# A change to a kernel

A Trainium2 kernel in raw Bass. Each change is traced through the code before it is run; then its result is given, and at the end why.

## The inputs

From the reference program:

~~~python
D_MODEL = 1024
BATCH = 1
SEQ = 256
DEPTH = 2
DEC_BATCH = 8
DEC_SEQ = 1
PAST_LEN = 1024
PAGE_SIZE = 128
BRANCH_W = D_MODEL // 2
HEAD_DIM = 64
ROPE_THETA = 500000.0
EPS = 1e-6
NEG = -1e30
FORCE = 1e9
Q_BLOCK = 128
HG_HEADS = 4
HG_K = BRANCH_W // HG_HEADS
HG_V = BRANCH_W // HG_HEADS
HG_CHUNK = 64
DSA_HEADS = BRANCH_W // HEAD_DIM
DSA_KV_HEADS = 2
IDX_HEADS = 8
IDX_DIM = 64
DSA_TOPK = 256
NSA_HEADS = BRANCH_W // HEAD_DIM
NSA_KV_HEADS = 2
CMP_BLOCK = 32
CMP_STRIDE = 16
CMP_HIDDEN = HEAD_DIM
SEL_BLOCK = 64
SEL_TOPN = 16
WINDOW = 512
DSA_KV_W = DSA_KV_HEADS * HEAD_DIM
NSA_KV_W = NSA_KV_HEADS * HEAD_DIM
IN_SPLITS = (
    HG_HEADS * HG_K, HG_HEADS * HG_K, HG_HEADS * HG_V, BRANCH_W,
    DSA_HEADS * HEAD_DIM, DSA_KV_W, DSA_KV_W, IDX_HEADS * IDX_DIM, IDX_DIM, IDX_HEADS, BRANCH_W,
    NSA_HEADS * HEAD_DIM, NSA_KV_W, NSA_KV_W, NSA_KV_W, NSA_KV_W, NSA_KV_W, NSA_KV_W, NSA_HEADS * 3, BRANCH_W,
    D_MODEL, D_MODEL, D_MODEL,
)
def setup_inputs(seed: int = 0) -> dict:
    key = jax.random.key(seed)
    ks = jax.random.split(key, 20)
    nrm = lambda k, shape, scale: scale * jax.random.normal(k, shape, jnp.float32)
    n_pages = PAST_LEN // PAGE_SIZE
    n_used = DEC_BATCH * n_pages
    n_phys = n_used + (n_used + 3) // 4
    page_table = jax.random.permutation(ks[2], n_phys)[:n_used].reshape(DEC_BATCH, n_pages).astype(jnp.int32)
    wc = min(WINDOW, PAST_LEN)
    return {
        'x_prompt': nrm(ks[0], (BATCH, SEQ, D_MODEL), 1.0),
        'x_sample': nrm(ks[1], (DEC_BATCH, DEC_SEQ, D_MODEL), 1.0),
        'cache_kv': nrm(ks[3], (DEPTH, n_phys, PAGE_SIZE, CACHE_W), 1.0),
        'page_table': page_table,
        'state_win': nrm(ks[4], (DEPTH, DEC_BATCH, wc, WIN_W), 1.0),
        'state_hgrn': nrm(ks[5], (DEPTH, DEC_BATCH, HG_HEADS, HG_K, HG_V), 0.3),
        'norm_g': 1.0 + nrm(ks[6], (DEPTH, D_MODEL), 0.02),
        'w_in': nrm(ks[7], (DEPTH, D_MODEL, IN_COLS), D_MODEL ** -0.5),
        'hgrn_lb_logits': nrm(ks[8], (DEPTH, HG_HEADS * HG_K), 0.5),
        'hgrn_onorm_g': 1.0 + nrm(ks[9], (DEPTH, HG_HEADS * HG_V), 0.02),
        'dsa_qk_norm_g': 1.0 + nrm(ks[10], (DEPTH, 2, HEAD_DIM), 0.02),
        'dsa_idx_k_norm_g': 1.0 + nrm(ks[11], (DEPTH, IDX_DIM), 0.02),
        'nsa_qk_norm_g': 1.0 + nrm(ks[12], (DEPTH, 4, HEAD_DIM), 0.02),
        'nsa_cmp_pe': nrm(ks[13], (DEPTH, 2, CMP_BLOCK, HEAD_DIM), 0.1),
        'nsa_cmp_w1': nrm(ks[14], (DEPTH, 2, CMP_BLOCK * HEAD_DIM, CMP_HIDDEN), (CMP_BLOCK * HEAD_DIM) ** -0.5),
        'nsa_cmp_b1': nrm(ks[15], (DEPTH, 2, CMP_HIDDEN), 0.01),
        'nsa_cmp_w2': nrm(ks[16], (DEPTH, 2, CMP_HIDDEN, HEAD_DIM), CMP_HIDDEN ** -0.5),
        'w_branch': nrm(ks[17], (DEPTH, 3, BRANCH_W, D_MODEL), BRANCH_W ** -0.5),
        'w_out': nrm(ks[18], (DEPTH, D_MODEL, D_MODEL), D_MODEL ** -0.5),
    }
def setup_inputs(seed=0):
    import zlib
    import numpy as np
    out = dict(_drawn_inputs(seed))
    spreads = {}
    factors = {'hgrn_onorm_g': 5.776,
     'dsa_qk_norm_g': 7.088,
     'dsa_idx_k_norm_g': 6.094,
     'nsa_qk_norm_g': 4.405,
     'nsa_cmp_pe': 5.228,
     'nsa_cmp_b1': 43.758}
    for name, (base, spread) in spreads.items():
        noise = np.random.default_rng([zlib.crc32(name.encode()), seed]).standard_normal(out[name].shape)
        drawn = base * np.exp(spread * noise) if base else spread * noise
        out[name] = jnp.asarray(drawn.astype(out[name].dtype))
    for name, factor in factors.items():
        out[name] = (out[name] * factor).astype(out[name].dtype)
    return out
~~~

## The kernel

This version passes the check below. Parts that the changes do not touch are left out, as marked.

~~~python
import numpy as np
import concourse.bass as bass
from concourse import mybir
from contextlib import ExitStack
F32 = mybir.dt.float32
I32 = mybir.dt.int32
ALU = mybir.AluOpType
ACT = mybir.ActivationFunctionType
AXX = mybir.AxisListType.X
D = 1024
LP = 256
NS = 8
LT = LP + NS
DEPTH = 2
# ... lines 15 to 18 left out
HD = 64
NH = 8
KD = D // 128
TOPK_P, TOPK_S = 64, 256
CB, CS = 32, 16
# ... lines 24 to 42 left out
NZ = 28
# ... lines 44 to 46 left out
SLABS = [
# ... lines 48 to 69 left out
FRONT = ["iq0", "iq1", "ikw", "rot iq", "dkv", "n1", "n2", "n3", "dq0", "ss k", "dq1", "rot k", "nq0", "ss dq", "nq1", "rot dq"]
# ... lines 71 to 78 left out
SLAB_OF = {s[0]: s for s in SLABS}
# ... lines 80 to 99 left out
JOB_AT, LAST_JOB, NJOB = {}, {}, 0
# ... lines 101 to 174 left out
def hybrid_step(nc, x_prompt, x_sample, cache_kv, page_table, state_win, state_hgrn, norm_g, w_in,
# ... lines 176 to 179 left out
    with ctx:
        def sb(name, shape, dt=F32):
            return ctx.enter_context(nc.sbuf_tensor(name, shape, dt))
        def sem(name):
            return ctx.enter_context(nc.semaphore(name))
        ctx.enter_context(nc.allow_non_contiguous_dma(reason="gains and biases of a few hundred elements"))
        cst = sb("cst", [128, NCONST])
        xT = sb("xT", [128, KD, LT])
        hT = sb("hT", [128, KD, LT])
        slab = sb("slab", [128, NSLOT, 2048])
        w1 = sb("w1", [128, 2, ST, 128])
        w2 = sb("w2", [HD, 3, 128])
# ... lines 192 to 205 left out
        gx = sb("gx", [128, KD])
        gains = sb("gains", [128, 7])
        small_row = sb("small_row", [128, 128])
        gains_row, norm_row = small_row[64:71, 0:HD], small_row[32:32 + KD, :]
        pe_row = small_row[0:CB, :].rearrange("p (a d) -> p a d", a=2)
        gho = sb("gho", [128, 4])
        peT = sb("peT", [128, 2, CB])
        b1 = sb("b1", [128, 2])
# ... lines 214 to 220 left out
        epsb = sb("epsb", [128, 1])
# ... lines 222 to 224 left out
        def at(off, *shape, rows=128):
            n = int(np.prod(shape))
            assert off + n <= ARENA, (off, shape)
            v = arena[0:rows, off:off + n]
            if len(shape) == 2:
                v = v.rearrange("p (a b) -> p a b", a=shape[0])
            if len(shape) == 3:
                v = v.rearrange("p (a b c) -> p a b c", a=shape[0], b=shape[1])
            if len(shape) == 4:
                v = v.rearrange("p (a b c d) -> p a b c d", a=shape[0], b=shape[1], c=shape[2])
            return v
        Z = at(0, NZ, LT)
# ... lines 237 to 257 left out
        S = at(14112, NS, 4, 128)
# ... lines 259 to 306 left out
        spill = nc.dram_tensor("spill", [2, 128, KD * LT], F32, kind="Internal").ap()
        idle = at(30400, LT)
# ... lines 309 to 314 stand in the diff
            return cst[0:rows, o:o + w]
        ident, head_ones, ones, rot = K("ident"), K("head_ones"), K("ones"), K("rot")
        lvl = K("levels").rearrange("p (l t) -> p l t", l=8).bitcast(I32)
        causal = K("causal")
        ps = ctx.enter_context(nc.psum_tensor("ps", [128, 8, 512], F32))
        all_steps = []
        class Steps:
            def __init__(self, name, steps, lead=0):
                self.sem, self.steps, self.done, self.lead = sem(name), list(steps), 0, lead
                self.n = len(self.steps)
                all_steps.append(self)
            def __call__(self, r, step):
                return r * self.n + (self.steps.index(step) + 1 + self.lead * self.n)
            def before(self, r, step):
                assert self.lead
                return r * self.n + (self.steps.index(step) + 1)
            def mark(self, step):
                assert self.steps[self.done % len(self.steps)] == step, (step, self.steps, self.done)
# ... lines 333 to 339 stand in the diff
        page_in = [[sem(f"page_in{i}{e}") for e in range(2)] for i in range(4)]
        win_in, rows_out, hg_out, hs_out, y_out, win_out = ([sem(f"win_in{i}") for i in range(2)], sem("rows_out"), sem("hg_out"), sem("hs_out"), sem("y_out"),
                                                    sem("win_out"))
        init_done, windows = sem("init_done"), sem("windows")
# ... lines 344 to 355 stand in the diff
        y_v = Steps("y_v", ["y 0", "y 1", "ys"])
        grp_a = Steps("grp_a", ["sq k", "rs k", "sq dq", "rs dq", "sq nq", "rs nq"])
# ... lines 358 to 410 left out
        seq_cols = slice(LP, LT)
# ... lines 412 to 462 left out
        def load_index_keys(engine, l, pair, pages):
            u = pair % 2
            engine.wait_ge(skey_p.sem, skey_p(l, f"T {pair - 2}") if pair >= 2 else skey_p.before(l, f"T {pair + 2}"))
# ... lines 466 to 470 left out
        def load_keys(engine, l, s, odd, pages):
            for k in range(4):
                u = s * 4 + k
                pg = page_rows(l, pages[s, 2 * k + odd])
                if s:
                    engine.wait_ge(pg_p.sem, pg_p(l, f"T {u - 4}"))
                    engine.wait_ge(pg_v.sem, pg_v(l, f"D {u - 4}"))
                engine.dma_start(kst[:, u % 4, odd, 0:128], pg[:, 0:128]).then_inc(page_in[u % 4][odd], 16)
                engine.dma_start(kst[:, u % 4, odd, 128:512], pg[:, 320:704]).then_inc(page_in[u % 4][odd], 16)
        def load_values(engine, l, s, odd, pages):
            for k in range(4):
                pg = page_rows(l, pages[s, 2 * k + odd])
                engine.dma_start(V[:, s, 2 * k + odd, :, :], key_and_selected(pg, 128)).then_inc(v_in[odd], 16)
        def first_keys(engine, l, odd, pages):
            engine.wait_ge(at_p.sem, at_p(l, "o 21"))
            load_keys(engine, l, 0, odd, pages)
            load_values(engine, l, 0, odd, pages)
# ... lines 488 to 512 stand in the diff
                    slot = SLOT_AT[name][0]
                    at_ = STREAM.index(name)
                    if l and at_ < NSLOT:
                        sp.wait_ge(ga_p.sem, ga_p(l - 1, LAST_USE[LAST_IN_SLOT[slot]]))
                    if at_ >= NSLOT:
# ... lines 518 to 520 left out
                        if old in SLAB_OF:
                            sp.wait_ge(proj_ready, l * NJOB + LAST_JOB[old])
# ... lines 523 to 552 left out
                for h in range(4):
                    sp.dma_start(S[:, :, h, :], state_hgrn[l1, :, h].rearrange("a s k v -> k (a s) v")).then_inc(S_in, 16)
                for name in GATES[3:] + STREAM[len(SLABS):len(SLABS) + 3]:
                    send(name)
                for kv in range(2):
                    for k in range(2):
                        sp.dma_start(w1[:, kv, :, k * HD:k * HD + HD],
                                     nsa_cmp_w1[l, kv].rearrange("(k t q) c -> k q t c", k=2, t=ST)[k]).then_inc(w1_in, 16)
# ... lines 561 to 591 left out
                for a in range(2):
                    sp.wait_ge(spill_out[a], l * 16 + 16)
# ... lines 594 to 600 stand in the diff
                sp.wait_ge(y_a.sem, y_a(0, f"y {t}"))
                sp.wait_ge(y_v.sem, y_v(0, f"y {t}"))
                for i in range(2):
                    sp.dma_start(y_prompt[0, i * 128:i * 128 + 128, t * 512:t * 512 + 512], xr[:, i, t * 512:t * 512 + 512]).then_inc(y_out, 16)
            sp.wait_ge(y_v.sem, y_v(0, "ys"))
            sp.dma_start(y_sample.rearrange("s o d -> s (o d)"), xsr).then_inc(y_out, 16)
            sp.wait_ge(y_out, 80)
        @block.gpsimd
        def _(pool):
            nc.gpsimd.memset(w2[:, :, :], 0.0)
# ... lines 611 to 614 left out
            pool.drain().then_inc(init_done, 1)
            pool.wait_ge(pages_in, 16)
            pages = page_numbers(pool, 1)
            for l in range(DEPTH):
                l1 = bass.ds(l, 1)
# ... lines 620 to 626 left out
                for t in range(2):
                    pool.dma_start(one(p_rows[l1, 0, t * 128:t * 128 + 128, :]), row[:, t, :]).then_inc(rows_out, 16)
                    pool.dma_start(one(p_win[l1, 0, t * 128:t * 128 + 128, :]), wrow[:, t, :]).then_inc(rows_out, 16)
                pool.dma_start(one(s_rows[l1, :, 0, :]), row[0:NS, 2, :]).then_inc(rows_out, 16)
                pool.dma_start(one(s_win[l1, :, WIN - 1, :]), wrow[0:NS, 2, :]).then_inc(rows_out, 16)
                pool.dma_start(s_win[l1, :, 0:WIN - 1, :].rearrange("a s w c -> (a s) w c"),
                               state_win[l1, :, 1:WIN, :].rearrange("a s w c -> (a s) w c")).then_inc(win_out, 16)
                pool.wait_ge(hg_a.sem, hg_a(l, "sfin"))
                pool.dma_start(p_hgrn[l1, 0].rearrange("a h k v -> k (a h) v"), cb[:, :, 0:128]).then_inc(hg_out, 16)
                pool.wait_ge(hg_v.sem, hg_v(l, "sn 1"))
                pool.dma_start(s_hgrn[l1].rearrange("a s h k v -> k (a s) h v"), S[:, :, :, :]).then_inc(hs_out, 16)
# ... lines 638 to 675 left out
            pool.wait_ge(rows_out, DEPTH * 96)
            pool.wait_ge(win_out, DEPTH * 16)
            pool.wait_ge(hg_out, DEPTH * 16)
            pool.wait_ge(hs_out, DEPTH * 16)
        def is_T(job):
            return job[0] not in "VS"
        @block.tensor
        def _(pe):
            mm = nc.tensor.matmul
            def keep_busy(bank, n):
                for _ in range(n):
                    mm(ps[:, bank, 0:LT], idle[:, 0:128], idle, start=True, stop=True)
            pe.wait_ge(idle_set, 1)
            keep_busy(5, 9)
# ... lines 690 to 712 stand in the diff
                    slot, use, dmas = SLOT_AT[name]
                    v = slab_view(name)
                    pe.wait_ge(slab_in[slot], (l * SLOT_DMAS[slot] + dmas) * 16)
                    jobs = SLAB_OF[name][2]
                    for j, job in enumerate(jobs):
# ... lines 718 to 729 stand in the diff
                        elif job[0] == "S":
                            heads = [slab_view(f"hi{i // 2}")[:, :, 128 * (i % 2):128 * (i % 2) + 128] for i in range(4)]
                            for k in range(KD):
                                for i in range(4):
                                    last = mm(ps[eight[i], n % 2, 0:128], hT[:, k, seq_cols], heads[i][:, k, :], start=(k == 0), stop=(k == KD - 1))
                            last.then_inc(proj_ready, 1)
                        else:
                            o, width = job[2], job[3]
# ... lines 738 to 741 left out
                            last.then_inc(proj_ready, 1)
                            if job[1] == "hv":
                                continue
                            pe.wait_ge(proj_free, l * NJOB + (n + 2))
# ... lines 746 to 748 left out
                            last.then_inc(proj_ready, 1)
                def group(step):
# ... lines 751 to 754 left out
                    if kind == "ss":
                        prev = {"k": "iq", "dq": "k", "nq": "dq"}[name]
                        pe.wait_ge(grp_a.sem, grp_a(l, f"sq {name}"))
# ... lines 758 to 760 left out
                        last.then_inc(grp_p.sem, grp_p.mark(f"ss {name}"))
                        return
# ... lines 763 to 770 stand in the diff
                for name in FRONT:
                    if name in SLAB_OF:
# ... lines 773 to 935 left out
                def outer(i):
                    for h in range(4):
                        last = mm(ps[:, (2, 3, 6, 7)[h], :], HK[eight[h], :], VD[eight[h], 4 * i:4 * i + 4, :], start=True, stop=True)
                    last.then_inc(hg_p.sem, hg_p.mark(f"kv {i}"))
# ... lines 940 to 942 left out
                nc.tensor.transpose(ps[:, 4, all4], od[all4], ident[all4, all4]).then_inc(hg_p.sem, hg_p.mark("odT"))
# ... lines 944 to 946 left out
                pe.wait_ge(hg_a.sem, hg_a(l, "sq"))
# ... lines 948 to 996 left out
                pe.wait_ge(w1_in, l * 64 + 64)
                for kv in range(2):
                    for t in range(ST):
                        last = mm(ps[:, kv, 0:2 * NPB + 2], w1[:, kv, t, :], XP[:, kv, t, :], start=(t == 0), stop=(t == ST - 1))
                    last.then_inc(cp_p.sem, cp_p.mark(f"h {kv}"))
# ... lines 1002 to 1007 stand in the diff
                pe.wait_ge(cp_a.sem, cp_a(l, "hid 1"))
                for g in range(2):
                    last = mm(ps[0:NCP, 5, g * HD:(g + 1) * HD], hidP[:, 1, g * NPB:g * NPB + NCP], w2[:, 2, 0:HD], start=True, stop=True)
# ... lines 1011 to 1013 left out
                for t in range(2):
                    for h in (0, 4, 1, 5, 2, 6, 3, 7):
                        r, j = halves[h // 4], h % 4
                        last = mm(ps[:, 4 + 2 * (h // 4) + t, j * NCP:j * NCP + NCP], Z[r, Z_NQ + j, t * 128:t * 128 + 128], ckP[r, 0:NCP], start=True, stop=True)
# ... lines 1018 to 1062 left out
                def compress(s, part):
# ... lines 1064 to 1067 left out
                    kv = part // 2
# ... lines 1069 to 1121 left out
                nc.tensor.transpose(ps[0:NCS, 4, 0:ROWS], sc4[0:ROWS, 0:NCS], ident[0:ROWS, 0:ROWS]).then_inc(dc_p.sem, dc_p.mark("t cmp"))
# ... lines 1123 to 1139 left out
                nc.tensor.transpose(ps[0:NS, 4, 384:448], dr[0:ROWS, 32:32 + NS], ident[0:ROWS, 0:ROWS]).then_inc(dc_p.sem, dc_p.mark("PT"))
# ... lines 1141 to 1161 left out
                pe.wait_ge(dc_v.sem, dc_v(l, "scaled"))
# ... lines 1163 to 1180 left out
                                last = mm(ps[:, d % 4, 0:LT], v[:, j, dd * 128:dd * 128 + 128], Y[:, a, j, :], start=(j == 0), stop=(j == 3))
                            last.then_inc(ga_p.sem, ga_p.mark(f"b {a} {d}"))
# ... lines 1183 to 1189 stand in the diff
                    last.then_inc(y_p.sem, y_p.mark(f"y {k}"))
# ... lines 1191 to 1197 stand in the diff
                    if ends and d >= 2:
# ... lines 1199 to 1211 stand in the diff
        IW_SCALE = NH ** -0.5 * HD ** -0.5
        taken = float(np.float32(TAKEN))
        @block.scalar
        def _(act):
            A = nc.scalar.activation
            def copy(out, in_, scale=1.0):
                return A(out, in_, ACT.Copy, scale=scale)
            def silu_gates(a):
                y = Y[:, a].rearrange("p a j t -> p (a j t)")
# ... lines 1221 to 1235 stand in the diff
                def evacuate(name, only=None):
                    for j, job in enumerate(SLAB_OF[name][2]):
                        if only not in (None, j):
                            continue
                        n = JOB_AT[name, j]
                        act.wait_ge(proj_ready, l * NJOB + (n + 1))
                        src = ps[0:min(job[3], 128), n % 2, 0:LT]
                        if job[0] == "F":
                            A(fT[:, job[1], :], src, ACT.Sigmoid)
                            A(kT[:, job[1], :], src, ACT.Sigmoid, scale=-1.0).then_inc(proj_free, 1)
                            continue
                        if job[0] == "S":
                            for i in range(4):
                                last = copy(HVs[eight[i], :], ps[eight[i], n % 2, 0:128])
                            last.then_inc(proj_free, 1)
                            continue
                        if name == "ikw":
# ... lines 1253 to 1256 left out
                            copy(Z[0:56, Z_IW, :], ps[HD:120, n % 2, 0:LT]).then_inc(proj_free, 1)
                            continue
                        if job[0] == "Y":
                            copy(Y[:, job[1] // 4, job[1] % 4, :], src).then_inc(proj_free, 1)
                            continue
                        if job[1] in SQUARES and job[0] == "T":
                            b, i, group = SQUARES[job[1]]
                            copy(Z[:, job[1], :], src)
                            A(SQ[b][:, i, :], src, ACT.Square).then_inc(proj_free, 1)
                            if job[1] == (Z_NWK if group == "k" else GROUPS[group][0] + 3):
                                act.drain().then_inc(grp_a.sem, grp_a.mark(f"sq {group}"))
                            continue
                        if job[0] == "T":
                            A(Z[0:job[3], job[1], :], src, ACT.Silu if name[:2] == "hq" else ACT.Copy).then_inc(proj_free, 1)
                            continue
                        dst = {"rows": row, "win": wrow, "hv": HV}[job[1]]
                        w, o = job[3], job[4]
                        copy(dst[:, 0:2, o:o + w], ps[:, n % 2, :].rearrange("p (t c) -> p t c", t=2)[:, :, 0:w]).then_inc(proj_free, 1)
                        if job[1] == "hv":
                            continue
                        act.wait_ge(proj_ready, l * NJOB + (n + 2))
                        copy(dst[0:NS, 2, o:o + w], ps[0:NS, (n + 1) % 2, 0:w]).then_inc(proj_free, 1)
                def roots(name):
                    n = GROUPS[name][1]
                    act.wait_ge(grp_p.sem, grp_p(l, f"ss {name}"))
# ... lines 1282 to 1288 stand in the diff
                        roots(name[3:])
                evacuate("hf0")
# ... lines 1291 to 1293 left out
                for t in range(3):
                    n = 128 if t < 2 else NS
                    b = 2 + 2 * t
                    copy(row[0:n, t, 0:448], ps[0:n, b, 0:448])
                    copy(row[0:n, t, 448:832], ps[0:n, b + 1, 0:384])
# ... lines 1299 to 1302 left out
                copy(iwP, ps[:, 2, 0:2 * NH].rearrange("p (t h) -> p t h", t=2), IW_SCALE).then_inc(pidx_a.sem, pidx_a.mark("iw"))
# ... lines 1304 to 1308 left out
                def relus(n):
# ... lines 1310 to 1312 left out
                    A(RL[:, n % 2, :], ps[:, 4 + n % 2, 0:384], ACT.Relu).then_inc(pidx_a.sem, pidx_a.mark(f"relu {n}"))
# ... lines 1314 to 1332 left out
                A(D_, fT[:, :, 0:LP], ACT.Ln).then_inc(hg_a.sem, hg_a.mark("ln"))
# ... lines 1334 to 1337 left out
                A(E_, E_, ACT.Exp).then_inc(hg_a.sem, hg_a.mark("e 0"))
                evacuate("hi1", 0)
                act.wait_ge(skey_p.sem, skey_p(l, "dot 3"))
                A(RI, ps[:, 6, :], ACT.Relu).then_inc(sidx_a.sem, sidx_a.mark("relu"))
# ... lines 1342 to 1344 left out
                def take(bank, func=ACT.Copy):
                    n = next(mixes)
                    act.wait_ge(mx_p.sem, mx_p(l, f"m {n}"))
                    A(mix_at[n], ps[:, bank, 0:LT], func).then_inc(mx_a.sem, mx_a.mark(f"m {n}"))
                for i in range(1, 9):
                    act.wait_ge(hg_v.sem, hg_v(l, f"d {i}"))
                    A(DE[i % 2], DE[i % 2], ACT.Exp).then_inc(hg_a.sem, hg_a.mark(f"e {i}"))
                    evacuate(*next(gates))
                act.wait_ge(hg_p.sem, hg_p(l, "a 7"))
                copy(AT[:, 2, :, :], ps[:, 6, :].rearrange("p (h t) -> p h t", h=4)).then_inc(hg_a.sem, hg_a.mark("far"))
# ... lines 1355 to 1361 left out
                copy(M_[:, 1, :].rearrange("p (b c) -> p b c", b=2), ps[:, 2:4, :]).then_inc(hg_a.sem, hg_a.mark("kfT"))
                act.wait_ge(hg_p.sem, hg_p(l, "kd"))
                copy(HK[all4], ps[all4, 5, 0:128]).then_inc(hg_a.sem, hg_a.mark("kd"))
                evacuate(*next(gates))
                act.wait_ge(hg_p.sem, hg_p(l, "sfin"))
                copy(cb[:, :, 0:128], ps[:, 4, :].rearrange("p (h v) -> p h v", h=4)).then_inc(hg_a.sem, hg_a.mark("sfin"))
# ... lines 1368 to 1371 left out
                copy(od[all4], ps[all4, 5, 128:256]).then_inc(hg_a.sem, hg_a.mark("od"))
                act.wait_ge(hg_p.sem, hg_p(l, "odT"))
                copy(HO[:, :, seq_cols], ps[:, 4, 0:128].rearrange("p (h s) -> p h s", h=4)[:, :, 0:NS]).then_inc(hg_a.sem, hg_a.mark("odT"))
                act.drain()
                A(HSQ, HO.rearrange("p h t -> p (h t)"), ACT.Square).then_inc(hg_a.sem, hg_a.mark("sq"))
# ... lines 1377 to 1380 left out
                A(hsq[:, 2, :], ps[:, 1, 0:352], ACT.Ln, scale=1.0 / 128, bias=epsb[:, :]).then_inc(hg_a.sem, hg_a.mark("ln ss"))
# ... lines 1382 to 1442 left out
                def shift(s):
                    act.wait_ge(dc_p.sem, dc_p(l, f"h {s}"))
                    copy(hbd, ps[HD:128, 6 + s % 2, 0:256].rearrange("p (x n) -> p x n", x=4)[:, :, 1:]).then_inc(dc_a.sem, dc_a.mark(f"hb {s}"))
                def hidden(s):
                    act.wait_ge(dc_v.sem, dc_v(l, f"sum {s}"))
# ... lines 1448 to 1450 left out
                def take_compressed(s):
                    act.wait_ge(dc_p.sem, dc_p(l, f"w {s}"))
                    copy(ckd[:, s, :], ps[:, 6 + s % 2, 256:256 + NCS])
                    copy(CV[0:NCS, s, :], ps[0:NCS, 6 + s % 2, 320:448]).then_inc(dc_a.sem, dc_a.mark(f"c {s}"))
# ... lines 1455 to 1489 left out
                copy(PTc[0:NCS, :], ps[0:NCS, 4, 0:ROWS]).then_inc(dc_a.sem, dc_a.mark("t cmp"))
# ... lines 1491 to 1505 left out
                for a in range(3):
# ... lines 1507 to 1511 left out
                    A(x, x, ACT.Sigmoid).then_inc(ga_a.sem, ga_a.mark(f"sg {a}"))
                take(3, ACT.Sigmoid)
                take(5, ACT.Sigmoid)
            for t in range(2):
                act.wait_ge(y_p.sem, y_p(0, f"y {4 * t + 3}"))
                copy(xr[:, 0, t * 512:t * 512 + 512], ps[:, 4 + t, :]).then_inc(y_a.sem, y_a.mark(f"y {t}"))
        @block.vector
        def _(ve):
            TT, TS, STT, TC = nc.vector.tensor_tensor, nc.vector.tensor_scalar, nc.vector.scalar_tensor_tensor, nc.vector.tensor_copy
# ... lines 1521 to 1525 left out
            ve.memset(epsb[:, :], EPS)
            ve.memset(lbl[:, DEPTH, :], 0.0)
            ve.memset(lb[:, :], 0.0)
            ve.memset(lb1[:, :], 1.0)
            ve.memset(sa[:, :], 0.0)
            ve.memset(tkv[:, :], 0.0)
# ... lines 1532 to 1548 stand in the diff
                RED(st[:, 0:4], lbl[:, 0:DEPTH, :].rearrange("p l h -> p h l"), AXX, ALU.max)
                ve.drain()
                TT(lbl[:, 0:DEPTH, :], lbl[:, 0:DEPTH, :], st[:, 0:4].unsqueeze(1).to_broadcast([128, DEPTH, 4]), ALU.subtract).then_inc(lb_v, 1)
                ve.wait_ge(lb_a, 1)
                RED(st[:, 0:4], lbl[:, 0:DEPTH, :].rearrange("p l h -> p h l"), AXX, ALU.add)
                ve.drain()
                nc.vector.reciprocal(st[:, 4:8], st[:, 0:4])
                ve.drain()
# ... lines 1557 to 1566 stand in the diff
                    z, n, normed, cols = GROUPS[name]
                    x = Z[:, z:z + n, :]
                    if normed:
                        ve.wait_ge(grp_a.sem, grp_a(l, f"rs {name}"))
                        for i in range(n):
                            c = cols[i]
                            last = STT(Z[:, z + i, :], Z[:, z + i, :], gains[:, c:c + 1], T1[:, i, :], ALU.mult, ALU.mult)
# ... lines 1574 to 1699 left out
                def sort_pairs():
                    r, x, o = slice(0, 64 + NS), sorted_, pairs_
                    d = NQ // 2
                    while d:
                        xs, os = (v[r].rearrange("p (n z d) -> p n z d", z=2, d=d) for v in (x, o))
# ... lines 1705 to 1776 left out
                TT(FQ[:, :, 0:ROWS:NS + 1], Z[:, Z_HQ:Z_HQ + 4, seq_cols], fT[:, :, seq_cols], ALU.mult).then_inc(hg_v.sem, hg_v.mark("fq"))
                TT(VD[all4], HVs[all4].unsqueeze(1).to_broadcast([96 + NS, NS, 128]),
                   K("own_32")[all4].unsqueeze(2).to_broadcast([96 + NS, NS, 128]), ALU.mult).then_inc(hg_v.sem, hg_v.mark("vd"))
# ... lines 1780 to 1784 left out
                for i in range(2):
                    ve.wait_ge(hg_p.sem, hg_p(l, f"kv {i}"))
# ... lines 1787 to 1805 left out
                def out_of_psum(a, t):
                    ve.wait_ge(at_p.sem, at_p(l, f"o {a}{t}"))
                    o, c = ps[:, 6 + t, :].rearrange("p (j t) -> p j t", j=4), slice(t * 128, t * 128 + 128)
                    last = TT(Y[:, 1, :, c], o, Y[:, 1, :, c], ALU.mult) if a == 0 else TC(OC[:, a, :, c], o)
                    last.then_inc(at_v.sem, at_v.mark(f"ev {a}{t}"))
                def normalised(a):
                    for t, g in GH:
# ... lines 1813 to 1816 left out
                        ve.drain()
                        TT(x, x, st[:, 16 + c:20 + c].unsqueeze(2).to_broadcast([128, 4, n]), ALU.mult)
# ... lines 1819 to 1824 stand in the diff
                ve.drain()
                TT(Y[:, 0], Y[:, 0], HO, ALU.mult)
# ... lines 1827 to 1836 left out
                for kv in range(2):
                    ve.wait_ge(cp_a.sem, cp_a(l, f"hb {kv}"))
                    TT(hS[:, kv, 0:2 * NPB + 1], ps[0:HD, kv, 0:2 * NPB + 1], hB[:, kv, 1:2 * NPB + 2], ALU.add)
                    ve.drain()
                    TT(hbias[0:HD, kv:kv + 1], hS[:, kv, 2 * NPB:2 * NPB + 1], b1[0:HD, kv:kv + 1], ALU.add)\
                        .then_inc(cp_v.sem, cp_v.mark(f"sum {kv}"))
# ... lines 1843 to 1852 left out
                TT(scb, scb, st[:, 0:16].unsqueeze(2).to_broadcast([128, 16, NCP]), ALU.subtract).then_inc(cp_v.sem, cp_v.mark("s"))
# ... lines 1854 to 1885 left out
                def join(s):
                    ve.wait_ge(dc_a.sem, dc_a(l, f"hb {s}"))
                    TT(hsd, ps[0:HD, 6 + s % 2, 0:256].rearrange("p (x n) -> p x n", x=4)[:, :, 0:NCS], hbd, ALU.add).then_inc(dc_v.sem, dc_v.mark(f"sum {s}"))
                for w in range(NU):
# ... lines 1890 to 1900 left out
                    last.then_inc(pg_v.sem, pg_v.mark(f"D {w}"))
# ... lines 1902 to 1943 left out
                TS(c4, c4, c40, None, ALU.mult).then_inc(dc_v.sem, dc_v.mark("n cmp"))
# ... lines 1945 to 1950 left out
                TC(d17, ps[lo, 3, 0:NSEL]).then_inc(dc_v.sem, dc_v.mark("imp"))
# ... lines 1952 to 1986 left out
                ve.drain().then_inc(dc_v.sem, dc_v.mark("scaled"))
# ... lines 1988 to 2016 left out
                        ve.drain().then_inc(ga_v.sem, ga_v.mark(f"b {a} {d}"))
# ... lines 2018 to 2025 stand in the diff
                        TC(xr[:, 1, t * 512:t * 512 + 512], ps[:, 6 + t, :]).then_inc(y_v.sem, y_v.mark(f"y {t}"))
                    ve.wait_ge(y_p.sem, y_p(0, "ys"))
                    TC(xsr.rearrange("p (b c) -> p b c", b=2), ps[0:NS, 0:2, :]).then_inc(y_v.sem, y_v.mark("ys"))
                TT(lb[:, :], lb[:, :], lbl[:, bass.ds(l + 1, 1), :].rearrange("p a h -> p (a h)"), ALU.add)
                ve.drain()
                TS(lb1[:, :], lb[:, :], -1.0, 1.0, ALU.mult, ALU.add)
# ... lines 2032 to 2057 left out
~~~

## The check

Each version is built for the chip and then run in the instruction-level simulator with its race detector on. The run must end, and the outputs must be finite and agree with the reference within bounds. A version can fail by a data race, a semaphore race, a deadlock, NaN or inf, wrong values, a read of memory that it has not written, or a refusal by the build. The simulator fills memory that was never written with NaN and refuses most reads of bytes that still belong to an earlier tile.

## Change 1, to the kernel above

~~~diff
--- before.py
+++ after.py
@@ -309,6 +309,8 @@
         xr = at(24000, 2, D)
         xsr = at(26048, D)[0:NS]
         SQX = at(18208, KD, LT)
+        XG = at(10656, KD, LT)
+        IQ_BANKS = (5, 6, 2, 3)
         rstd = at(23500, LT)
         def K(name, rows=128):
             o, w = CONST[name]
@@ -333,7 +335,7 @@
                 self.done += 1
                 return 1
         consts_in, x_in, pages_in, small_in = sem("consts_in"), sem("x_in"), sem("pages_in"), sem("small_in")
-        w1_in = sem("w1_in")
+        w1_in, rest_in = sem("w1_in"), sem("rest_in")
         S_in, gsel_in, v_in = sem("S_in"), sem("gsel_in"), [sem(f"v_in{i}") for i in range(2)]
         slab_in = [sem(f"slab_in{i}") for i in range(NSLOT)]
         ik_in = [[sem(f"ik_in{u}{i}") for i in range(2)] for u in range(2)]
@@ -344,12 +346,15 @@
         x_ready = sem("x_ready")
         first_in, lb_in = sem("first_in"), sem("lb_in")
         idle_set = sem("idle_set")
-        nx_p = Steps("nx_p", [f"xT {k}" for k in range(KD)])
+        nx_p = Steps("nx_p", ["xs"] + [f"xT {k}" for k in range(KD)])
+        x0_a = Steps("x0_a", [f"x {k}" for k in range(KD)])
         nx_v = Steps("nx_v", [f"x {k}" for k in range(KD)])
         lb_v, lb_a = sem("lb_v"), sem("lb_a")
         proj_ready, proj_free = sem("proj_ready"), sem("proj_free")
         norm_a = Steps("norm_a", [f"sq {k}" for k in range(KD)] + ["rstd"])
-        norm_v = Steps("norm_v", ["small"] + [f"hT {k}" for k in range(KD)])
+        norm_v = Steps("norm_v", ["sum"] + [f"hT {k}" for k in range(KD)])
+        xg_v = Steps("xg_v", [f"g {k}" for k in range(KD)])
+        iq_v = Steps("iq_v", [f"q {n}" for n in range(4)])
         norm_p = Steps("norm_p", ["small", "sum"])
         y_p = Steps("y_p", [f"y {k}" for k in range(KD)] + ["ys"])
         y_a = Steps("y_a", ["y 0", "y 1"])
@@ -488,25 +493,23 @@
         def window_values(engine, l, s):
             sw = state_win[l, s].rearrange("(t p) c -> p t c", t=4)
             engine.dma_start(Vw[:, s, :, :], sw[:, :, 128:256]).then_inc(v_in[1], 16)
+        def small_loads(engine, l):
+            l1 = bass.ds(l, 1)
+            engine.dma_start(norm_row, norm_g[l1, :].rearrange("a (k p) -> (a k) p", k=KD)).then_inc(small_in, 16)
+            engine.dma_start(gains_row[0:2, :], dsa_qk_norm_g[l1].rearrange("a g d -> (a g) d")).then_inc(small_in, 16)
+            engine.dma_start(gains_row[2:3, :], dsa_idx_k_norm_g[l1]).then_inc(small_in, 16)
+            engine.dma_start(gains_row[3:7, :], nsa_qk_norm_g[l1].rearrange("a g d -> (a g) d")).then_inc(small_in, 16)
+            engine.dma_start(pe_row, nsa_cmp_pe[l1].rearrange("a k s d -> s (a k) d")).then_inc(small_in, 16)
+            engine.dma_start(gho[:, :], hgrn_onorm_g[l1, :].rearrange("a (h v) -> v (a h)", h=4)).then_inc(rest_in, 16)
+            engine.dma_start(b1[0:HD, :], nsa_cmp_b1[l1].rearrange("a k d -> d (a k)")).then_inc(rest_in, 16)
+            for i, (kv, c) in enumerate(((0, 0), (0, HD), (1, 0))):
+                engine.dma_start(w2[:, i, c:c + HD], nsa_cmp_w2[l, kv]).then_inc(rest_in, 16)
         @block.sync
         def _(sp):
             sp.dma_start(cst[:, 0:NFIRST], const[:, 0:NFIRST]).then_inc(first_in, 16)
             for t in range(2):
                 sp.dma_start(xr[:, t, :], x_prompt[0, t * 128:t * 128 + 128]).then_inc(x_in, 16)
             sp.dma_start(xsr, x_sample.rearrange("s o d -> s (o d)")).then_inc(x_in, 16)
-            def small_loads(l):
-                l1 = bass.ds(l, 1)
-                sp.dma_start(norm_row, norm_g[l1, :].rearrange("a (k p) -> (a k) p", k=KD)).then_inc(small_in, 16)
-                sp.dma_start(gho[:, :], hgrn_onorm_g[l1, :].rearrange("a (h v) -> v (a h)", h=4)).then_inc(small_in, 16)
-                sp.dma_start(gains_row[0:2, :], dsa_qk_norm_g[l1].rearrange("a g d -> (a g) d")).then_inc(small_in, 16)
-                sp.dma_start(gains_row[2:3, :], dsa_idx_k_norm_g[l1]).then_inc(small_in, 16)
-                sp.dma_start(gains_row[3:7, :], nsa_qk_norm_g[l1].rearrange("a g d -> (a g) d")).then_inc(small_in, 16)
-                sp.dma_start(pe_row, nsa_cmp_pe[l1].rearrange("a k s d -> s (a k) d")).then_inc(small_in, 16)
-                sp.dma_start(b1[0:HD, :], nsa_cmp_b1[l1].rearrange("a k d -> d (a k)")).then_inc(small_in, 16)
-                for i, (kv, c) in enumerate(((0, 0), (0, HD), (1, 0))):
-                    sp.dma_start(w2[:, i, c:c + HD], nsa_cmp_w2[l, kv]).then_inc(small_in, 16)
-            sp.wait_ge(init_done, 2)
-            small_loads(0)
             for l in range(DEPTH):
                 l1 = bass.ds(l, 1)
                 def send(name):
@@ -594,7 +597,7 @@
                     sp.wait_ge(dx_p.sem, dx_p(l, "x 0"))
                     sp.dma_start(sig[a], spill[a]).then_inc(back_in[a], 16)
                 if l + 1 < DEPTH:
-                    small_loads(l + 1)
+                    small_loads(sp, l + 1)
                 for name in STREAM[STREAM.index("b10"):]:
                     send(name)
             for t in range(2):
@@ -690,23 +693,21 @@
             pe.wait_ge(first_in, 16)
             pe.wait_ge(init_done, 2)
             def small_transposes(l):
-                pe.wait_ge(small_in, l * 160 + 160)
-                nc.tensor.transpose(ps[:, 7, 0:71], small_row[0:71, :], ident[0:71, 0:71]).then_inc(norm_p.sem, norm_p.mark("small"))
-            def sum_squares(l, k):
-                pe.wait_ge(norm_a.sem, norm_a(l, f"sq {k}"))
-                last = mm(ps[:, 6, 0:LT], ones, SQX[:, k, :], start=(k == 0), stop=(k == KD - 1))
-                if k == KD - 1:
-                    last.then_inc(norm_p.sem, norm_p.mark("sum"))
+                pe.wait_ge(small_in, l * 80 + 80)
+                nc.tensor.transpose(ps[:, 7, 384:455], small_row[0:71, :], ident[0:71, 0:71]).then_inc(norm_p.sem, norm_p.mark("small"))
+            def sum_squares(l):
+                pe.wait_ge(norm_v.sem, norm_v(l, "sum"))
+                mm(ps[:, 7, 0:LT], ones, SQX[:, 0, :], start=True, stop=True).then_inc(norm_p.sem, norm_p.mark("sum"))
+            small_transposes(0)
             pe.wait_ge(x_in, 48)
             for k in range(KD):
-                c = slice(k * 128, k * 128 + 128)
+                last = nc.tensor.transpose(ps[:, 4, k * NS:k * NS + NS], xsr[:, k * 128:k * 128 + 128], ident[0:NS, 0:NS])
+            last.then_inc(nx_p.sem, nx_p.mark("xs"))
+            for k in range(KD):
                 for t in range(2):
-                    nc.tensor.transpose(ps[:, k, t * 128:t * 128 + 128], xr[:, t, c], ident)
-                nc.tensor.transpose(ps[:, k, LP:LT], xsr[:, c], ident[0:NS, 0:NS]).then_inc(nx_p.sem, nx_p.mark(f"xT {k}"))
-            pe.wait_ge(nx_v.sem, nx_v(0, f"x {KD - 1}"))
-            small_transposes(0)
-            for k in range(KD):
-                sum_squares(0, k)
+                    o = (k % 2) * LP + t * 128
+                    last = nc.tensor.transpose(ps[:, k // 2, o:o + 128], xr[:, t, k * 128:k * 128 + 128], ident)
+                last.then_inc(nx_p.sem, nx_p.mark(f"xT {k}"))
             pe.sem_inc(skey_p.sem, skey_p.n)
             for l in range(DEPTH):
                 def project(name, only=None):
@@ -718,12 +719,23 @@
                         if only not in (None, j):
                             continue
                         n = JOB_AT[name, j]
+                        if n < 4:
+                            if n >= 2:
+                                pe.wait_ge(x0_a.sem, x0_a(0, f"x {2 * n + 1}"))
+                            if n >= 2 and l:
+                                pe.wait_ge(nx_v.sem, nx_v(l - 1, f"x {4 + n}"))
+                            for k in range(KD):
+                                if n == 0:
+                                    pe.wait_ge(xg_v.sem, xg_v(l, f"g {k}"))
+                                if n == 1 and k == 3:
+                                    sum_squares(l)
+                                last = mm(ps[:, IQ_BANKS[n], 0:LT], v[:, k, job[2]:job[2] + 128], XG[:, k, :], start=(k == 0), stop=(k == KD - 1))
+                            last.then_inc(proj_ready, 1)
+                            continue
                         pe.wait_ge(proj_free, l * NJOB + (n + 1))
                         if is_T(job):
                             for k in range(KD):
-                                if n == 0:
-                                    if k == 0:
-                                        keep_busy(5, 7)
+                                if n == 4:
                                     pe.wait_ge(norm_v.sem, norm_v(l, f"hT {k}"))
                                 last = mm(ps[0:job[3], n % 2, 0:LT], v[:, k, job[2]:job[2] + job[3]], hT[:, k, :], start=(k == 0), stop=(k == KD - 1))
                             last.then_inc(proj_ready, 1)
@@ -763,8 +775,7 @@
                     if normed:
                         pe.wait_ge(grp_v.sem, grp_v(l, f"zn {name}"))
                     else:
-                        jl = max(JOB_AT[nm, j] for nm in ("iq0", "iq1") for j in range(2))
-                        pe.wait_ge(proj_free, l * NJOB + (jl + 3))
+                        pe.wait_ge(iq_v.sem, iq_v(l, "q 3"))
                     for i in range(n):
                         last = mm(ps[:, 2 + i, 0:LT], K("rot"), Z[:, z + i, :], start=True, stop=True)
                     last.then_inc(grp_p.sem, grp_p.mark(f"rot {name}"))
@@ -1002,6 +1013,7 @@
                 mix(2)
                 pe.wait_ge(at_v.sem, at_v(l, "ev 21"))
                 pe.wait_ge(cp_a.sem, cp_a(l, "hid 0"))
+                pe.wait_ge(rest_in, l * 80 + 80)
                 for g in range(2):
                     last = mm(ps[:, 4, 0:NCP], w2[:, g, :], hidP[:, 0, g * NPB:g * NPB + NCP], start=(g == 0), stop=(g == 1))
                 last.then_inc(cp_p.sem, cp_p.mark("out 0"))
@@ -1183,7 +1195,7 @@
                 pe.wait_ge(ga_v.sem, ga_v(l, "b 2 7"))
                 ends = l == DEPTH - 1
                 def rows_again(k):
-                    pe.wait_ge(nx_v.sem, nx_v(l + 1, f"x {k}"))
+                    pe.wait_ge(nx_v.sem, nx_v(l, f"x {k}"))
                     c = slice((k % 4) * 128, (k % 4) * 128 + 128)
                     for t in range(2):
                         last = nc.tensor.transpose(ps[:, 4 + 2 * t + k // 4, c], xT[:, k, t * 128:t * 128 + 128], ident)
@@ -1191,7 +1203,7 @@
                 for d in range(KD):
                     v = arrived(f"o{d // 2}")
                     if d >= 4:
-                        pe.wait_ge(nx_v.sem, nx_v(l + 1, f"x {d - 4}"))
+                        pe.wait_ge(nx_v.sem, nx_v(l, f"x {d - 4}"))
                     for k in range(KD):
                         last = mm(ps[:, d % 4, 0:LT], v[:, k, (d % 2) * 128:(d % 2) * 128 + 128], mT[:, k, :], start=(k == 0), stop=(k == KD - 1))
                     last.then_inc(ga_p.sem, ga_p.mark(f"o {d}"))
@@ -1199,13 +1211,9 @@
                         rows_again(d - 2)
                     if not ends and d == 1:
                         small_transposes(l + 1)
-                    if not ends and d >= 2:
-                        sum_squares(l + 1, d - 2)
-                for k in (KD - 2, KD - 1):
-                    if ends:
-                        rows_again(k)
-                    else:
-                        sum_squares(l + 1, k)
+                if ends:
+                    rows_again(KD - 2)
+                    rows_again(KD - 1)
             for k in range(KD):
                 last = nc.tensor.transpose(ps[0:NS, k // 4, (k % 4) * 128:(k % 4) * 128 + 128], xT[:, k, seq_cols], ident)
             last.then_inc(y_p.sem, y_p.mark("ys"))
@@ -1221,15 +1229,25 @@
                 A(y, y, ACT.Silu)
             act.sem_inc(proj_free, 2)
             act.wait_ge(init_done, 2)
+            small_loads(nc.scalar, 0)
             for l in range(DEPTH):
                 A(spare[:, :], epsb[:, :], ACT.Ln)
+                if l == 0:
+                    act.wait_ge(nx_p.sem, nx_p(0, "xs"))
+                    copy(xT[:, :, seq_cols], ps[:, 4, 0:KD * NS].rearrange("p (k s) -> p k s", k=KD))
                 for k in range(KD):
-                    act.wait_ge(nx_v.sem, nx_v(l, f"x {k}"))
+                    if l == 0:
+                        act.wait_ge(nx_p.sem, nx_p(0, f"xT {k}"))
+                        copy(xT[:, k, 0:LP], ps[:, k // 2, (k % 2) * LP:(k % 2) * LP + LP]).then_inc(x0_a.sem, x0_a.mark(f"x {k}"))
+                        act.drain()
+                    else:
+                        act.wait_ge(nx_v.sem, nx_v(l - 1, f"x {k}"))
                     A(SQX[:, k, :], xT[:, k, :], ACT.Square).then_inc(norm_a.sem, norm_a.mark(f"sq {k}"))
                 act.wait_ge(norm_p.sem, norm_p(l, "sum"))
-                A(rstd, ps[:, 6, 0:LT], ACT.Ln, scale=1.0 / D, bias=epsb[:, :])
+                A(rstd, ps[:, 7, 0:LT], ACT.Ln, scale=1.0 / D, bias=epsb[:, :])
                 act.drain()
                 A(rstd, rstd, ACT.Exp, scale=-0.5).then_inc(norm_a.sem, norm_a.mark("rstd"))
+                act.sem_inc(proj_free, 4)
                 if l == 0:
                     act.wait_ge(lb_v, 1)
                     A(lbl[:, 0:DEPTH, :], lbl[:, 0:DEPTH, :], ACT.Exp).then_inc(lb_a, 1)
@@ -1282,7 +1300,7 @@
                     A(T1[:, 0:n, :], ps[:, 2:2 + n, 0:LT], ACT.Ln, bias=epsb[:, :])
                     act.drain()
                     A(T1[:, 0:n, :], T1[:, 0:n, :], ACT.Exp, scale=-0.5).then_inc(grp_a.sem, grp_a.mark(f"rs {name}"))
-                for name in FRONT:
+                for name in FRONT[2:]:
                     if name in SLAB_OF:
                         evacuate(name)
                     elif name[:2] == "ss":
@@ -1532,17 +1550,23 @@
             for q, h in enumerate(quarter):
                 ve.memset(sgn[h, :], -1.0 if q in (1, 2) else 1.0)
             ve.drain().then_inc(init_done, 1)
-            for k in range(KD):
-                ve.wait_ge(nx_p.sem, nx_p(0, f"xT {k}"))
-                TC(xT[:, k, :], ps[:, k, 0:LT]).then_inc(nx_v.sem, nx_v.mark(f"x {k}"))
             def small(l):
                 ve.wait_ge(norm_p.sem, norm_p(l, "small"))
-                TC(gx[:, :], ps[:, 7, 32:32 + KD])
+                TC(gx[:, :], ps[:, 7, 416:416 + KD])
                 for h in halves:
-                    TC(gains[h, :], ps[0:HD, 7, 64:71])
+                    TC(gains[h, :], ps[0:HD, 7, 448:455])
                     for a, r in enumerate(halves):
-                        TC(peT[h, a, :], ps[r, 7, 0:CB])
-                ve.drain().then_inc(norm_v.sem, norm_v.mark("small"))
+                        TC(peT[h, a, :], ps[r, 7, 384:384 + CB])
+                ve.drain()
+            def weighted(l, k):
+                TS(XG[:, k, :], xT[:, k, :], gx[:, k:k + 1], None, ALU.mult).then_inc(xg_v.sem, xg_v.mark(f"g {k}"))
+            def square_added(l, k):
+                ve.wait_ge(norm_a.sem, norm_a(l, f"sq {k}"))
+                last = TT(SQX[:, 0, :], SQX[:, 0, :], SQX[:, k, :], ALU.add)
+                if k == KD - 1:
+                    last.then_inc(norm_v.sem, norm_v.mark("sum"))
+                else:
+                    ve.drain()
             def lower_bounds():
                 ve.wait_ge(lb_in, 32)
                 ve.wait_ge(consts_in, 16)
@@ -1557,10 +1581,27 @@
                 TT(lbl[:, 0:DEPTH, :], lbl[:, 0:DEPTH, :], st[:, 4:8].unsqueeze(1).to_broadcast([128, DEPTH, 4]), ALU.mult)
                 ve.drain().then_inc(x_ready, 1)
             small(0)
+            ve.wait_ge(nx_p.sem, nx_p(0, "xs"))
+            TT(XG[:, :, seq_cols], ps[:, 4, 0:KD * NS].rearrange("p (k s) -> p k s", k=KD), gx[:, :].unsqueeze(2).to_broadcast([128, KD, NS]), ALU.mult)
+            for k in range(KD):
+                ve.wait_ge(nx_p.sem, nx_p(0, f"xT {k}"))
+                TS(XG[:, k, 0:LP], ps[:, k // 2, (k % 2) * LP:(k % 2) * LP + LP], gx[:, k:k + 1], None, ALU.mult)\
+                    .then_inc(xg_v.sem, xg_v.mark(f"g {k}"))
+            for k in range(1, KD):
+                square_added(0, k)
             for l in range(DEPTH):
+                def scaled(n):
+                    name, j = ("iq0", "iq1")[n // 2], n % 2
+                    ve.wait_ge(proj_ready, l * NJOB + (n + 1))
+                    TT(Z[:, SLAB_OF[name][2][j][1], :], ps[:, IQ_BANKS[n], 0:LT], rstd, ALU.mult).then_inc(iq_v.sem, iq_v.mark(f"q {n}"))
                 ve.wait_ge(norm_a.sem, norm_a(l, "rstd"))
+                scaled(0)
+                scaled(1)
                 for k in range(KD):
                     STT(hT[:, k, :], xT[:, k, :], gx[:, k:k + 1], rstd, ALU.mult, ALU.mult).then_inc(norm_v.sem, norm_v.mark(f"hT {k}"))
+                scaled(2)
+                scaled(3)
+                ve.drain()
                 if l == 0:
                     lower_bounds()
                 for name in ("iq", "k", "dq", "nq"):
@@ -1819,6 +1860,7 @@
                         ve.drain().then_inc(at_v.sem, at_v.mark(f"n {a}{t}{g}"))
                 masked(0, 0)
                 ve.wait_ge(hg_a.sem, hg_a(l, "rs"))
+                ve.wait_ge(rest_in, l * 80 + 80)
                 rs = HSQ.rearrange("p (h t) -> p h t", h=4)
                 for h in range(4):
                     STT(HO[:, h, :], HO[:, h, :], gho[:, h:h + 1], rs[:, h, :], ALU.mult, ALU.mult)
@@ -2018,8 +2060,15 @@
                 for d in range(KD):
                     ve.wait_ge(ga_p.sem, ga_p(l, f"o {d}"))
                     TT(xT[:, d, :], xT[:, d, :], ps[:, d % 4, 0:LT], ALU.add).then_inc(nx_v.sem, nx_v.mark(f"x {d}"))
-                    if d == 2 and l + 1 < DEPTH:
-                        small(l + 1)
+                    if l + 1 < DEPTH and d >= 2:
+                        if d == 2:
+                            small(l + 1)
+                        ve.drain()
+                        for k in range(3) if d == 2 else [d]:
+                            weighted(l + 1, k)
+                        square_added(l + 1, d - 1)
+                if l + 1 < DEPTH:
+                    square_added(l + 1, KD - 1)
                 if l == DEPTH - 1:
                     for t in range(2):
                         ve.wait_ge(y_p.sem, y_p(0, f"y {4 * t + 3}"))
~~~

### Trace

1. Hunks in order.
- `XG` at arena 10656, 8×264 = 2112 words; `IQ_BANKS = (5, 6, 2, 3)`.
- New semaphores `rest_in`, `x0_a`, `xg_v`, `iq_v`; `nx_p` gains "xs"; `norm_v` trades "small" for "sum".
- `small_loads` takes an engine: five DMAs on `small_in`, five on `rest_in`; layer 0's move from SP to ScalarE.
- PE prologue: small transpose to bank 7 columns 384:455; one sum matmul in bank 7; `xsr` transposes into bank 4; `xr` transposes packed two k per bank, banks 0..3; the `nx_v` wait goes.
- Jobs n<4 multiply `XG` into `IQ_BANKS[n]`; hT waits move to n==4.
- "rot iq" waits `iq_v` "q 3"; `rest_in` waits before `w2` and `gho`.
- `nx_v` rounds shift from l+1 to l; tail `sum_squares` goes.
- ScalarE copies `xT` out of PSUM in layer 0, reads bank 7, adds 4 to `proj_free`, skips `FRONT[:2]`.
- VectorE: `small` reads new columns; `weighted`, `square_added`, `scaled` added; it reads banks 4 and 0..3 to form `XG`.

2. DMA counts. `small_in`: 5×16 = 80 per layer, wait `l*80+80`. `rest_in`: gho, b1, three w2 = 80 per layer, waits `l*80+80`. `b1` is read in `hbias` on VectorE after its `rest_in` wait before the `gho` STT. The removed `sp.wait_ge(init_done, 2)` is replaced by `act.wait_ge(init_done, 2)` just before `small_loads(nc.scalar, 0)`, so the `w2` memset still precedes the load. Counts agree.

3. Space and indices. `XG` spans 10656..12768, below `S` at 14112 and above `Z` (0..7392). What else lies there is in left-out lines. Small transpose: 384+32 = 416 for `gx`, 384+64 = 448..455 for gains, 384..416 for `peT`; offsets match `small_row`. The `xr` packing: k=0 gives bank 0 columns 0:256, k=1 bank 0 columns 256:512, k=7 bank 3 columns 256:512; readers use `ps[:, k // 2, (k % 2) * LP:...]`, which agrees.

4. Semaphore rounds. `nx_v` loses its prologue round, so layer l's tail marks round l; `nx_v(l, "x d-4")` and `nx_v(l-1, "x k")` follow. `norm_v` order per layer: "sum", then hT 0..7, as marked. `proj_free`: 2 initial, +4 after rstd, then job 4 waits `l*NJOB+5`, met by 6 in layer 0. Marks line up.

5. Deadlock question in layer 0. PE job 0 waits "g k" (VectorE, needs only "small", "xs", "xT k"). Job 1 at k=3 waits `norm_v` "sum", which needs `norm_a` "sq 1..7", which need ScalarE's copies, which need only `nx_p`. rstd follows "sum"; `scaled(0)` waits `proj_ready` 1, `scaled(1)` 2. Job 2 waits `x0_a` "x 5", job 3 "x 7". Each wait has a producer that does not wait back. No cycle.

6. Bank 4 in the prologue. PE raises "xs" (`nx_p` = 1) on the last transpose into `ps[:, 4, 0:64]`. ScalarE: `act.wait_ge(nx_p.sem, nx_p(0, "xs"))`, then `copy(xT[:, :, seq_cols], ps[:, 4, 0:KD * NS]...)`. VectorE: `ve.wait_ge(nx_p.sem, nx_p(0, "xs"))`, then `TT(XG[:, :, seq_cols], ps[:, 4, 0:KD * NS]...)`. Does either wait on the other? ScalarE's copy carries no increment, and VectorE's only earlier waits are `norm_p` "small" and `nx_p`, both from PE. Both engines read bank 4 on all 128 partitions, released by the same count. The Trainium skill, "PSUM — Partial Sum Buffer", states that two engines on one bank × quadrant at once raise a collision, ScalarE read against VectorE read included, and that guarding must be by bank, not address. Nothing printed orders these two reads: a bank conflict.

7. Banks 0..3 in the prologue. "xT 0" (`nx_p` = 2) fires after k=0's two transposes into bank 0 columns 0:256. PE goes straight to k=1, writing bank 0 columns 256:512, with no wait in `for k in range(KD): for t in range(2)`. ScalarE, after `nx_p(0, "xT 0")`, reads `ps[:, 0, 0:256]`; VectorE, after the same value, reads it too in `TS(XG[:, k, 0:LP], ...)`. So the k=0 readers are unordered against PE's k=1 write in the same bank at disjoint columns, which that page also counts as a collision, and against each other. The same holds for k=2 against k=3 (bank 1), k=4/5 (bank 2), k=6/7 (bank 3). In the old code each k had its own bank and a single reader, VectorE. The missing ordering holds on every schedule.

8. Bank reuse by jobs n<4. Job 2 writes bank 2, last read for k=4,5: ScalarE through `x0_a` "x 5", VectorE through job 0's wait on "g 7". Job 3 writes bank 3: "x 7" and "g 7". In layer 1, `nx_v(0, "x 6")` and "x 7" cover banks 6%4 = 2 and 3. Banks 5 and 6 in layer 1 depend on earlier readers in left-out lines. Job 4 writes bank 0 after "hT 0", which follows rstd, hence all ScalarE copies. Closed where printed.

9. Bank 7. `small(l)` reads columns 384:455 and drains before `square_added`; the sum matmul waits "sum", later on VectorE. ScalarE's Ln read of `ps[:, 7, 0:LT]` waits `norm_p` "sum". `small_transposes(1)` comes a whole layer later. Ordered.

10. `SQX` accumulation. `square_added(0, 1)` waits "sq 1"; ScalarE's queue is strict FIFO and "sq 1" counts 2 completions, so `SQX[:, 0]` is written. Each add drains before the next; the last increments "sum". ScalarE's Square of `xT[:, k, :]` follows `act.drain()`, which also covers the `seq_cols` copy. In the tail, `ve.drain()` precedes `weighted`, and d=2..7 plus the final call add k=1..7, with "g 0..7" marked in order.

11. hT and Z. The STT reads `xT` after "rstd", later than ScalarE's copies. `scaled` has one PSUM input and SBUF `rstd`, legal; scaling per token column after the projection equals projecting hT, provided `rstd` is equal on all partitions, which the `ones` matmul gives. "rot iq" writes banks 2..5 after "q 3", when VectorE has read 5, 6, 2, 3.

12. Weighing. Counts, values and liveness close on printed lines. The unordered PSUM accesses of steps 6 and 7 sit in the prologue, before any other risk: ScalarE and VectorE on bank 4 after "xs", then PE's k=1 write against the k=0 readers in bank 0. The overlap of `XG` with unseen buffers would come later. The forecast is a PSUM bank conflict reported as a data race.

Verdict before the run: it fails with a data race (chance of passing: 10 in 100).

### Result

The version failed with a data race.

~~~text
PsumBankConflict: PSUM bank conflict (core 0): Activation READ(ps) and the earlier DVE READ(ps) both use PSUM bank 4, partitions 0-31, and nothing orders them: the earlier instruction is DVE instruction #19 and engine Activation is only synchronized with DVE instructions through #11.
Prior Instruction I-10306 : DVE TensorTensor wait:S[nx_p]>=1 out=[dt.float32@arena_set+10912:[[30680, 128], [264, 8], [1, 8]]] in=[dt.float32@ps_set+2048:[[4096, 128], [1, 64]], dt.float32@gx_set:[[8, 128], [1, 8], [0, 8]]] op=AluOpType.mult 
Current Instruction I-8973 : ACT Activation wait:S[nx_p]>=1 out=[dt.float32@xT_set+256:[[2112, 128], [264, 8], [1, 8]]] in=[dt.float32@ps_set+2048:[[4096, 128], [1, 64]], 0, 1, 0] func=ActivationFunctionType.Copy 
~~~

## Trying a fix

Steps 6 and 7 found it. `I-8973` is ScalarE's "xs" copy, `I-10306` VectorE's multiply: both wait `S[nx_p]>=1` and read bank 4; ScalarE knows DVE only through #11, not #19. A repair needs one reader per bank, released after PE's last write there; reading `xT` spares VectorE PSUM.

~~~diff
--- before.py
+++ after.py
@@ -1238,5 +1238,5 @@
                 for k in range(KD):
                     if l == 0:
-                        act.wait_ge(nx_p.sem, nx_p(0, f"xT {k}"))
+                        act.wait_ge(nx_p.sem, nx_p(0, f"xT {k | 1}"))
                         copy(xT[:, k, 0:LP], ps[:, k // 2, (k % 2) * LP:(k % 2) * LP + LP]).then_inc(x0_a.sem, x0_a.mark(f"x {k}"))
                         act.drain()
@@ -1582,10 +1582,7 @@
                 ve.drain().then_inc(x_ready, 1)
             small(0)
-            ve.wait_ge(nx_p.sem, nx_p(0, "xs"))
-            TT(XG[:, :, seq_cols], ps[:, 4, 0:KD * NS].rearrange("p (k s) -> p k s", k=KD), gx[:, :].unsqueeze(2).to_broadcast([128, KD, NS]), ALU.mult)
             for k in range(KD):
-                ve.wait_ge(nx_p.sem, nx_p(0, f"xT {k}"))
-                TS(XG[:, k, 0:LP], ps[:, k // 2, (k % 2) * LP:(k % 2) * LP + LP], gx[:, k:k + 1], None, ALU.mult)\
-                    .then_inc(xg_v.sem, xg_v.mark(f"g {k}"))
+                ve.wait_ge(x0_a.sem, x0_a(0, f"x {k}"))
+                weighted(0, k)
             for k in range(1, KD):
                 square_added(0, k)
~~~

ScalarE alone reads banks 0 to 4, each pair after its odd "xT", so PE has left that bank. `x0_a` "x 0" follows the `seq_cols` copy in ScalarE's queue, so `weighted(0, k)` reads a complete `xT` slice. The `xg_v` marks keep their order, and ScalarE never waits for `XG`, so no cycle arises. The remaining risk is a second fault that this one hid: `XG` overlapping a buffer in left-out lines, or layer 1's reuse of banks 5 to 7. Passing is somewhat likelier than not. Chance of passing: 62 in 100.

The patched version passed the check.

The run bears out the forecast: with ScalarE the only reader of banks 0 to 4 in the prologue, no conflict is left that the check reports; the patched version was not run on a chip. The patch cures the fault. It gives up VectorE's own read of PSUM in parallel with ScalarE's, and each even `k` now waits for its odd partner. The `{k | 1}` wait was not tested alone. Two sentences of the try need correcting. One reader per bank is not the only repair: both readers may stay if waits order them against each other and against PE's writes in the bank. ScalarE does wait for `XG` indirectly: its wait for `norm_p` "sum" depends on PE's job 1, which comes after job 0's waits for `xg_v`. There is still no cycle, because the ScalarE copies that `XG` needs all come before that wait.

## Why change 1 failed

The deciding rule comes from the Trainium skill, "PSUM — Partial Sum Buffer": two engines must not use one bank × quadrant at once, read against read included. Before the change each k had its own bank, and VectorE alone read these transposes.

A chip would be harmed whenever the reads overlap in time: by that page the run ends with a collision error and colliding readers mostly get wrong data (not run on a chip).

The trace in hindsight. The verdict of failure by a data race was right. Step 6 decided it: it named both reads of bank 4 behind `nx_p` = 1. Step 7's further fault, two k packed per bank with TensorE writing one half while two engines may read the other, was not reached in the first run; the patched version closes it by waiting for the odd "xT" of each pair and by letting VectorE read `xT` instead of these banks. Step 3 left the neighbours of `XG` to left-out lines, and step 8 did the same for the earlier readers of banks 5 and 6 in layer 1. The patched version changes neither and passed, so the check found no fault there.

To carry over. When a change lets two engines access the same PSUM bank × quadrant, whether they read or write and whichever columns they use, check that the two accesses are ordered. Two readers that both wait on the producer's increment are not ordered against each other by it.
